# A change to a kernel

A Trainium2 kernel in raw Bass. Each change is traced through the code before it is run; then its result is given, and at the end why.

## The inputs

From the reference program:

~~~python
D_MODEL = 1024
BATCH = 1
SEQ = 256
DEPTH = 2
N_MEM = 256
D_MIX = D_MODEL
CONV_HEADS = 4
CONV_DIM = D_MIX // 4
CONV_WIDTH = 3
REC_HEADS = 4
REC_DIM = D_MIX // 2
REC_HEAD_DIM = REC_DIM // REC_HEADS
REC_EXPAND = 128
REC_FDIM = REC_HEADS * REC_EXPAND
CHUNK = 64
POOL_DIM = D_MIX - CONV_DIM - REC_DIM
POOL_WINDOWS = (2, 4, 8, 16)
POOL_GROUP = POOL_DIM // len(POOL_WINDOWS)
D_IN = 3 * CONV_DIM + 2 * REC_FDIM + 2 * REC_DIM + POOL_DIM
CA_HEADS = 4
CA_HEAD_DIM = D_MODEL // CA_HEADS
D_FF = 2816
ALPHA = (2.0 * DEPTH) ** 0.25
BETA = (8.0 * DEPTH) ** -0.25
LN_EPS = 1e-5
RMS_EPS = 1e-6
DEPTH_2 = 1
PLE_DIM = 256
LRU_WIDTH = D_MODEL
LRU_BLOCKS = 8
LRU_BLOCK = LRU_WIDTH // LRU_BLOCKS
CONV_WIDTH_2 = 4
LRU_C = 8.0
LRU_A_MIN = 0.9
LRU_A_MAX = 0.999
GLA_HEADS = 4
GLA_DK = D_MODEL // 2 // GLA_HEADS
GLA_DV = D_MODEL // GLA_HEADS
GLA_RANK = 16
GLA_TAU = 16.0
GLA_CHUNK = 64
N_EXPERTS = 32
TOP_K = 4
D_FF_2 = D_MODEL
SWIGLU_LIMIT = 7.0
SWIGLU_ALPHA = 1.702
def setup_inputs(seed=0):
    out = dict(first_inputs(seed))
    for name, value in second_inputs(seed + 1).items():
        if name != "x":
            out[name + "_2"] = value
    return out
def setup_inputs(seed=0):
    import zlib
    import numpy as np
    out = dict(_drawn_inputs(seed))
    spreads = {}
    factors = {'rec_norm_g': 4.74,
     'pool_scale': 3.691,
     'ln2_g_2': 8.66,
     'ln2_b_2': 8.146,
     'w_ple_gate_2': 23.656,
     'b_ple_gate_2': 200.0,
     'p_2': 5.97,
     'w_ple_2': 5.932}
    for name, (base, spread) in spreads.items():
        noise = np.random.default_rng([zlib.crc32(name.encode()), seed]).standard_normal(out[name].shape)
        drawn = base * np.exp(spread * noise) if base else spread * noise
        out[name] = __import__('jax').numpy.asarray(drawn.astype(out[name].dtype))
    for name, factor in factors.items():
        out[name] = (out[name] * factor).astype(out[name].dtype)
    return out
~~~

## The kernel

This version passes the check below. Parts that the changes do not touch are left out, as marked.

~~~python
from contextlib import ExitStack, contextmanager
import numpy as np
import concourse.bass as bass
from concourse import mybir
F32 = mybir.dt.float32
F32R = mybir.dt.float32r
U8 = mybir.dt.uint8
ALU = mybir.AluOpType
ACT = mybir.ActivationFunctionType
AX = mybir.AxisListType
P = 128
T = 256
TT = T // P
D = 1024
DT = D // P
LAYERS = 2
FF = 2816
CH = 256
NCH = FF // CH
RING = 12
# ... lines 21 to 26 left out
EXPERTS = 32
TOPK = 4
LIMIT = 7.0
CAP = 64
# ... lines 31 to 43 left out
WH, XH, XL, ML = 6, 9, 10, 11
LNP = {0: KT, 1: PR, 2: KT, 3: IG, "A": IG, "B": IG}
BDOWN, BUPROWS, ROUTER, BEFORE = 5120, TH + 1024, 20000, 20256
EXTRA = (1024, Y, XC, IG, V, R)
# ... lines 48 to 54 stand in the diff
    def __init__(self):
        self.place, self.per = {}, {}
        self.old_place, self.old_per = None, None
        self.slots = {}
# ... lines 59 to 63 left out
    def __init__(self, book, sem, key, unit=1):
        self.book, self.sem, self.key, self.unit = book, sem, key, unit
        self.n, self.loops = 0, []
    def add(self, name):
        self.n += 1
        assert (self.key, name) not in self.book.place, (self.key, name)
        self.book.place[self.key, name] = (self.n, tuple(self.loops))
        return self.sem
    def at(self, name, plus=0, **iters):
        if self.book.old_place is None:
            return 1
        n, loops = self.book.old_place[self.key, name]
        v = plus + n
        for loop in loops:
            per = self.book.old_per[self.key, loop]
            it = iters[loop] if loop in iters else self.book.iters[loop]
            if per and not (isinstance(it, int) and it == 0):
                v = v + it * per
        return v * self.unit
# ... lines 83 to 97 left out
class Fork:
# ... lines 99 to 102 left out
    def end(self, branch, offset):
        for i, ln in enumerate(self.lines):
            self.book.place[ln.key, (self.name, branch)] = (ln.n, ())
            if self.book.old_place is not None:
                ends = [self.book.old_place[ln.key, (self.name, b)][0] for b in ("few", "many")]
                if max(ends) > ln.n:
                    if ln.n > self.start[i]:
                        self.eng.wait_ge(ln.sem, ln.n + offset[i])
                    self.eng.sem_inc(ln.sem, max(ends) - ln.n)
            self.most[i] = max(self.most[i], ln.n)
            ln.n = self.start[i]
    def level(self, branch, ln):
        mark = (self.name, "level")
        self.book.place[ln.key, mark + (branch,)] = (ln.n, ())
        if self.book.old_place is not None:
            most = max(self.book.old_place[ln.key, mark + (b,)][0] for b in ("few", "many"))
            if most > ln.n:
                self.eng.wait_ge(ln.sem, ln.n)
                self.eng.sem_inc(ln.sem, most - ln.n)
# ... lines 122 to 144 left out
def program(nc, book, a):
    book.iters = {}
    with ExitStack() as ctx:
# ... lines 148 to 154 left out
        work_halves, at = {}, 0
# ... lines 156 to 163 left out
        hT = sb("hT", [P, DT, T])
        ident = sb("ident", [P, P])
# ... lines 166 to 183 left out
        ps = ctx.enter_context(nc.psum_tensor("ps", [P, 8, 512], F32))
        loaded = [line(f"loaded{s}", 16) for s in range(RING + len(EXTRA))]
        used = [line(f"used{s}") for s in range(RING + len(EXTRA))]
        emptied = [line(f"emptied{b}") for b in range(8)]
        pe_full = line("pe_full")
        act_done = line("act_done")
        dve_done = line("dve_done")
# ... lines 191 to 206 left out
        def w(off, size, shape=None, **kw):
            v = work[:, off:off + size]
            return v.rearrange(shape, **kw) if shape else v
# ... lines 210 to 220 left out
        xh = ring_halves[XH][:].rearrange("p (k t) -> p k t", k=DT)
        xl = ring_halves[XL][:].rearrange("p (k t) -> p k t", k=DT)
        mh = work_halves[MEMH][:].rearrange("p (k t) -> p k t", k=DT)
        ml = ring_halves[ML][:].rearrange("p (k t) -> p k t", k=DT)
# ... lines 225 to 254 left out
        def before_ln(tag):
            n, L = tag if len(tag) == 2 else (tag[0], 0)
            return {0: ("x",) if L == 0 else (3, L - 1), 1: (0, L), 2: (1, L), 3: (2, L), "A": (3, LAYERS - 1),
                    "B": ("A",)}[n]
        def cell(s):
            return ring[:, s, :] if s < RING else w(EXTRA[s - RING], SLOT)
# ... lines 261 to 266 stand in the diff
        def plain(eng):
            eng.sem_inc(passed, 1)
        block = ctx.enter_context(nc.Block())
        @block.sync
        def _(sp):
            xin = a["x"].rearrange("a (t p) n -> p (a t) n", p=P)
            sp.dma_start(ident[:], a["c_ident"]).then_inc(x_in[0].add("ident"), 16)
# ... lines 274 to 290 left out
            def load_pair(name, second, src):
# ... lines 292 to 305 left out
                elif s == RING + 2:
                    sp.wait_ge(h_ready.sem, h_ready.at(("h", ("A",))))
                    sp.wait_ge(dve_done.sem, dve_done.at("rows"))
                else:
                    sp.wait_ge(pe_full.sem, pe_full.at(("ple", 1, 1)))
                    sp.wait_ge(dve_done.sem, dve_done.at(("y", "g", 3)))
                lo, step = EXTRA[s - RING], EXTRA[s2 - RING] - EXTRA[s - RING]
                dst = w(lo, 2 * step, "p (s n) -> p s n", s=2)[:, :, 0:SLOT]
                sp.dma_start(dst, src.rearrange("p (s n) -> p s n", s=2)).then_inc(loaded[s].sem, 16)
            def columns(wt, c0):
                return wt.rearrange("(k p) n -> p k n", p=P)[:, :, c0:c0 + CH]
# ... lines 317 to 324 left out
            def params():
# ... lines 326 to 338 left out
                for nm, at in COLS_EVEN_ODD.items():
                    sp.dma_start(work[at:at + 4, Y + 384:Y + 640], a[nm].rearrange("a (k n) -> (a k) n", n=CH))\
# ... lines 341 to 351 left out
            def ffn(tag, wg, wu, wd):
# ... lines 353 to 356 left out
                def gate(c):
                    load((tag, "gate", c), g[:, L, :, c * CH:c * CH + CH], "p (k n) -> p k n", k=DT)
                def up(c):
                    load((tag, "up", c), u[:, L, :, c * CH:c * CH + CH], "p (k n) -> p k n", k=DT)
# ... lines 361 to 364 left out
                if tag[0] == "f2":
                    sp.wait_ge(pe_full.sem, pe_full.at(("sc", 3, L)))
# ... lines 367 to 383 left out
            for L in range(LAYERS):
# ... lines 385 to 388 left out
                def win_cols(name, c0):
                    load((name, L), win[:, L, :, c0:c0 + CH], "p (k n) -> p k n", k=DT)
                def full_cols(name, nm, c0):
                    load((name, L), wl(nm)[:, L, :, c0:c0 + CH], "p (k n) -> p k n", k=DT)
# ... lines 393 to 399 left out
                for j in range(4):
                    full_cols(f"ck{j}", "ca_k", CH * j)
# ... lines 402 to 407 left out
                sp.wait_ge(pe_full.sem, pe_full.at(("ms", "r", 1, L)))
                ln_params((1, L), lng, lnb, L * 4 + 1)
                for j in range(4):
                    full_cols(f"cq{j}", "ca_q", CH * j)
# ... lines 412 to 415 left out
            def cols2(name, c0):
                load(name, columns(win2, c0), "p (k n) -> p k n", k=DT)
            for j in range(4):
                cols2(f"xa{j}", CH * j)
            load("glr", win2.rearrange("(k p) n -> p k n", p=P)[:, :, 5120:5136], "p (k n) -> p k n", k=DT)
            for j in range(2):
                cols2(f"q{j}", 2048 + CH * j)
            cols2("k0", 2560)
            load("lrur", a["lru_w_r_2"].rearrange("a g c d -> c (a g) d"), "p (g d) -> p g d", g=8)
            cols2("k1", 2560 + CH)
# ... lines 426 to 434 left out
            for j in range(4):
                cols2(f"go{j}", 4096 + CH * j)
            for j in range(4):
                cols2(f"mb{j}", 6160 + CH * j)
            for j in range(4):
                cols2(f"ga{j}", 1024 + CH * j)
            sp.wait_ge(dve_done.sem, dve_done.at("scan"))
            ln_params(("A",), a["ln1_g_2"], a["ln1_b_2"])
# ... lines 443 to 448 left out
            for j in range(4):
                cols2(f"ma{j}", 5136 + CH * j)
# ... lines 451 to 455 left out
            sp.wait_ge(pe_full.sem, pe_full.at(("O", "g", 3)))
# ... lines 457 to 461 left out
            def expert(i, e):
                for k in range(0, DT, 2):
                    load_pair(weight(i, "u", k), weight(i, "u", k + 1), wup[:, e, k // 2, :])
                for j in range(0, 4, 2):
                    load_pair(weight(i, "d", j), weight(i, "d", j + 1), wdn[:, e, j // 2, :])
            pos[0] = 0
# ... lines 468 to 478 stand in the diff
            for j in range(4):
                load(f"pg{j}", rows(wpg, 2 * j), "p (k n) -> p k n", k=2)
            s = pos[0] % RING
# ... lines 482 to 495 left out
        def _(pe):
            for s in range(RING + len(EXTRA)):
                pe.sem_inc(used[s].sem, 1)
            for b in range(8):
                pe.sem_inc(emptied[b].sem, 1)
            def open_bank(b, name):
                emptied[b].add(name)
                pe.wait_ge(emptied[b].sem, emptied[b].at(name))
            def evacuated(b, name):
                pe.wait_ge(emptied[b].sem, emptied[b].at(name, 1))
# ... lines 506 to 511 left out
            def full(mm, name):
                mm.then_inc(pe_full.add(name), 1)
            def by_columns(name, bank, xhigh=xh, xlow=xl):
# ... lines 515 to 517 left out
                for pt in range(2):
                    for k in range(DT):
                        o = k * CH + pt * P
                        for n, (wt, x) in enumerate(((high, xhigh), (high, xlow), (low, xhigh))):
                            mm = pe.matmul(ps[:, bank, pt * T:pt * T + T], wt[:, o:o + P], x[:, k, :],
                                           start=(k == 0 and n == 0), stop=(k == DT - 1 and n == 2))
# ... lines 524 to 533 left out
            def by_rows(name, lhs, start=False, stop=False, opening=None, t0_event=None):
                pe.wait_ge(lo_done.sem, lo_done.at(name))
                for t in range(TT):
# ... lines 537 to 541 left out
                    if t == 0 and t0_event:
                        full(mm, t0_event)
# ... lines 544 to 546 left out
            def strip(tag, k):
                return bass.ds(CH * (k // 2) + k % 2, P, step=2) if tag[0] == "A" else slice(k * P, k * P + P)
            def transposes(tag, t, src):
# ... lines 550 to 552 left out
                for k in range(DT):
# ... lines 554 to 557 left out
                    mm = pe.transpose(ps[:, b + k // 4, (k % 4) * P:(k % 4) * P + P], src[:, t, strip(tag, k)],
                                      ident[:])
                full(mm, ("T", tag, t))
            def normed(tag, t):
                pe.wait_ge(dve_done.sem, dve_done.at(("hn", tag, t)))
            def turned_copied(tag, t):
                for b in range(2):
                    evacuated(t_bank(tag, t) + b, ("T", tag, t))
            def tail(tag, parts):
# ... lines 567 to 571 left out
                full(mm, ("t0", tag))
# ... lines 573 to 578 left out
            def first_pair(tag, pair):
                (a_name, a_bank), (b_name, b_bank) = pair
                def half(name, bank, t, pts):
                    for pt in pts:
                        for k in range(DT):
                            o = k * CH + pt * P
                            mm = pe.matmul(ps[:, bank, pt * T + t * P:pt * T + t * P + P],
                                           ring[:, slot_of[name], o:o + P], hT[:, k, t * P:t * P + P],
                                           start=(k == 0), stop=(k == DT - 1))
# ... lines 588 to 600 left out
            def whole_columns(name, bank):
                open_bank(bank, name)
                s = arrived(name)
                for pt in range(2):
                    for k in range(DT):
                        mm = pe.matmul(ps[:, bank, pt * T:pt * T + T],
                                       ring[:, s, k * CH + pt * P:k * CH + pt * P + P], hT[:, k, :],
                                       start=(k == 0), stop=(k == DT - 1))
# ... lines 609 to 611 left out
            def ffn(tag, before, after):
# ... lines 613 to 629 left out
                def turn_memory(t):
# ... lines 631 to 634 left out
                    for k in range(DT):
                        mm = pe.transpose(ps[:, b + k // 4, (k % 4) * P:(k % 4) * P + P],
                                          ring[:, s, t * D + k * P:t * D + k * P + P], ident[:])
                    if t == 0:
                        full(mm, ("T", "mem", 0))
                    else:
                        release(mm, "mem")
                for c in range(1, 9):
# ... lines 643 to 645 left out
                    if opening and c == 5:
                        pe.wait_ge(prm.sem, prm.at("all"))
                        open_bank(0, "params")
                        for b, n in enumerate((128, 102, 16)):
                            pe.transpose(ps[:, 0, b * P:b * P + n], work[0:n, Y + b * P:Y + b * P + P],
                                         ident[0:n, 0:n])
                        for r in range(2):
                            mm = pe.transpose(ps[:, 0, 272 + 8 * r:280 + 8 * r],
                                              work[0:8, bass.ds(Y + 384 + r, P, step=2)], ident[0:8, 0:8])
                        full(mm, "params")
# ... lines 656 to 662 left out
            def level(tag, lv):
# ... lines 664 to 668 left out
                if lv == 8:
                    open_bank(6, ("A", tag, lv, 0))
# ... lines 671 to 673 left out
                    full(mm, ("A", tag, lv, 0))
                    return
                for t in range(TT):
                    b = (6 if lv % 2 == 0 else 2) + t
                    open_bank(b, ("A", tag, lv, t))
# ... lines 679 to 761 left out
            def cross_attention(L):
# ... lines 763 to 772 left out
                def turn(hd, bank):
# ... lines 774 to 776 left out
                    for t in range(TT):
                        for mt in range(2):
                            mm = pe.transpose(ps[:, bank, mt * T + t * P:mt * T + t * P + P],
                                              prob[:, t, mt * P:mt * P + P], ident[:])
                    full(mm, ("pT", hd, L))
                def weighted(hd, turned_bank, bank):
                    evacuated(turned_bank, ("pT", hd, L))
# ... lines 784 to 790 left out
                    full(mm, ("co", hd, L))
                def mixed_ready(hd, bank):
                    evacuated(bank, ("co", hd, L))
# ... lines 794 to 830 left out
            for k in range(DT):
                mm = pe.matmul(ps[0:16, 0, 0:T], ring[:, s, k * 16:k * 16 + 16], hT[:, k, :],
                               start=(k == 0), stop=(k == DT - 1))
# ... lines 834 to 837 left out
            def lru(which, js, banks):
                s = arrived("lru" + which)
                for j, b in zip(js, banks):
# ... lines 841 to 845 left out
                    if j < 3:
                        full(mm, ("lru", which, j))
# ... lines 848 to 854 left out
            evacuated(0, "glr")
            s = arrived("glg")
            for j in range(2):
# ... lines 858 to 862 left out
                if j == 0:
                    full(mm, ("zg", 0))
# ... lines 865 to 872 left out
            evacuated(1, "q0")
            evacuated(2, "q1")
            evacuated(3, "k0")
            evacuated(2, "k1")
# ... lines 877 to 882 left out
            for b in range(4, 8):
                evacuated(b, "v")
            outputs(g, 8, w(V, 2048, "p (t n) -> p t n", t=TT))
            by_columns("ga3", 1)
            for j in range(2):
# ... lines 888 to 894 left out
                full(mm, ("ms", "g", j))
# ... lines 896 to 916 left out
            after = ("A",)
# ... lines 918 to 921 left out
            full(mm, ("t0", after))
# ... lines 923 to 928 left out
            def router(t):
# ... lines 930 to 932 left out
                for k in range(DT):
                    mm = pe.matmul(ps[:, 2 * t, 0:32], hT[:, k, t * P:t * P + P], w(ROUTER + k * 32, 32),
                                   start=False, stop=(k == DT - 1))
                full(mm, ("router", t))
            def embedding(t, half):
# ... lines 938 to 942 left out
                full(mm, ("ple", t, half))
# ... lines 944 to 946 left out
            for t in range(TT):
                for kt in range(2):
                    mm = pe.transpose(ps[:, 1, kt * T + t * P:kt * T + t * P + P],
                                      w(PTOK + t * 256 + kt * P, P), ident[:])
            full(mm, "ptok")
            pe.wait_ge(tables.sem, tables.at("all"))
            router(0)
            evacuated(1, "ptok")
# ... lines 955 to 959 left out
            for r in range(4):
                mm = pe.transpose(ps[:, 3, r * P:r * P + P], work[:, bass.ds(BUPROWS + r, P, step=4)], ident[:])
            full(mm, "bup")
# ... lines 963 to 971 left out
            full(mm, "pos")
            embedding(1, 1)
            open_bank(1, "gT")
            pe.wait_ge(dve_done.sem, dve_done.at("gates"))
# ... lines 976 to 990 stand in the diff
            def whole_rows(name, lhs, is_first, is_last, here=False):
                s = slot_of[name] if here else arrived(name)
                for kk in range(2):
                    for t in range(TT):
                        for half in range(2):
                            mm = pe.matmul(ps[:, 4 + 2 * t + half, :], lhs(kk, t),
# ... lines 997 to 1009 stand in the diff
                        lo = half * CAP
                        mm = pe.matmul(ps[:, 4 + 2 * t + half, :], work[lo:lo + CAP, GGT + t * P:GGT + t * P + P],
                                       work[lo:lo + CAP, YS:YS + 512], start=False, stop=False,
                                       skip_group_check=True)
                    if name == "end few":
                        full(mm, (name, t))
                if name != "end few":
                    full(mm, name)
            def few():
# ... lines 1019 to 1026 stand in the diff
                        for x in range(2):
                            for lo, c0 in ((0, 0), (CAP, D)):
                                mm = pe.matmul(ps[lo:lo + CAP, x, :],
                                               work[:, XG + k * CAP:XG + k * CAP + CAP],
                                               cell(s)[:, c0 + 512 * x:c0 + 512 * x + 512],
                                               start=(k == 0), stop=(k == DT - 1))
# ... lines 1033 to 1038 stand in the diff
                    for f in range(4):
                        mm = pe.transpose(ps[:, x, f * P:f * P + P],
                                          gut[:, bass.ds(512 * x + f, P, step=4)], ident[:])
# ... lines 1042 to 1048 stand in the diff
                    full(mm, (ph, "GT"))
                def down(ph):
                    open_bank(3, (ph, "y"))
                    for j in range(4):
# ... lines 1053 to 1056 left out
                        for kk in range(2):
                            f = 2 * j + kk
                            for half in range(2):
                                mm = pe.matmul(ps[half * CAP:half * CAP + CAP, 3, :],
                                               work[:, ACTS + f * CAP:ACTS + f * CAP + CAP],
                                               cell(s)[:, kk * D + half * 512:kk * D + half * 512 + 512],
                                               start=(f == 0), stop=(f == DT - 1))
                        mm.then_inc(used[s].sem, 1)
# ... lines 1065 to 1083 stand in the diff
                def gate_up(ph, j):
                    for what, bank, c0 in (("g", 2 * (j % 2), 0), ("u", 2 * (j % 2) + 1, D)):
                        open_bank(bank, (ph, "all", what, j))
                        for pt in range(2):
                            o = c0 + 512 * (j // 2) + 2 * (j % 2) + pt
                            for k in range(DT):
# ... lines 1090 to 1092 left out
                                mm = pe.matmul(ps[:, bank, pt * T:pt * T + T], cell(s)[:, bass.ds(o, P, step=4)],
                                               hT[:, k, :], start=(k == 0), stop=(k == DT - 1))
                                if (j, what, pt) == (3, "u", 1):
                                    mm.then_inc(used[s].sem, 1)
                        if (j, what) != (3, "u"):
                            full(mm, (ph, "all", what, j))
# ... lines 1099 to 1103 left out
                def expert(ph):
                    gate_up(ph, 0)
                    gate_up(ph, 1)
                    open_acc((ph, "moe"))
                    down(ph, 0)
                    gate_up(ph, 2)
                    down(ph, 1)
# ... lines 1111 to 1121 stand in the diff
                        b = 4 + 2 * t + half
                        open_bank(b, "summed")
                        mm = pe.matmul(ps[:, b, :], ident[:], hn[:, t, half * 512:half * 512 + 512],
                                       start=True, stop=True)
                    full(mm, ("end many", t))
            def gate_biases(branch):
                row = arrived("bpg")
                for b in range(4):
                    open_bank(b, ("pg", branch))
                    o = 512 * (b % 2)
                    mm = pe.matmul(ps[:, b, :], ones[0:1, :], ring[0:1, row, o:o + 512], start=True, stop=False)
                mm.then_inc(used[row].sem, 1)
# ... lines 1134 to 1141 stand in the diff
            n = pe.value_load(most[0:1, 0:1])
            with pe.If(n < CAP + 1):
                few()
                gate_biases("few")
                fork.end("few", [0] * 9)
            with pe.Else():
                many()
                gate_biases("many")
                fork.end("many", [0] * 9)
# ... lines 1151 to 1170 left out
            full(mm, ("pg", 0))
            turned_copied(last, 1)
            for half in range(2):
                for j in range(4):
                    mm = gate_part(1, half, j)
                full(mm, ("pg", 1, half))
        @block.scalar
        def _(act):
            def done(ins, name):
                ins.then_inc(act_done.add(name), 1)
            def mine(name):
                act.wait_ge(act_done.sem, act_done.at(name))
            def copy_out(bank, dst, src=None):
                nc.scalar.copy(dst, ps[:, bank, :] if src is None else src).then_inc(emptied[bank].sem, 1)
            def pe_group(name):
                act.wait_ge(pe_full.sem, pe_full.at(name))
# ... lines 1187 to 1197 left out
            def evac_T(tag, t, gname=None, i=None):
                pe_group(("T", tag, t))
                b = t_bank(tag, t)
                tok = slice(t * P, t * P + P)
                if gname is None:
                    copy_out(b, hT[:, 0:4, tok], ps[:, b, :].rearrange("p (k t) -> p k t", k=4))
# ... lines 1204 to 1216 left out
            def turned_p():
                pe_group("ptok")
                copy_out(1, w(PTURN, 512))
            def ln(tag, gname, i, between=None):
                parts = tail_of(tag)
                for t in range(TT):
# ... lines 1223 to 1228 left out
                    if tag[0] != "A":
# ... lines 1230 to 1232 left out
            def ffn(tag):
# ... lines 1234 to 1244 left out
                def memory_high(t):
                    b = 2 - 2 * t
                    if t == 0:
                        pe_group(("T", "mem", 0))
# ... lines 1249 to 1255 left out
                for c in range(1, 11):
# ... lines 1257 to 1262 left out
                    if opening and c == 5:
                        pe_group("params")
# ... lines 1265 to 1282 left out
            def squares(tag, units):
                for j in range(units // 2):
                    pe_group(("O", tag, j))
                    done(nc.scalar.activation(work[:, PR + 512 * j:PR + 512 * j + 512], ps[:, obank(tag, j), :],
                                              ACT.Square), ("sq", tag, j))
            def roots(names, n, eps, bank=0):
                for j, name in enumerate(names):
                    pe_group(name)
                    nc.scalar.activation(work[:, Q + 512 * j:Q + 512 * j + 512], ps[:, bank + j, :], ACT.Sqrt,
                                         bias=epsc[:, eps:eps + 1], scale=1.0 / n).then_inc(emptied[bank + j].sem, 1)
            def mix(L):
# ... lines 1294 to 1298 left out
                for j in range(2):
                    slot_used(act, (f"rq{j}", L))
                    copy_out(2 + j, work[:, Q + 512 * j:Q + 512 * j + 512])
                    next_high((f"rq{j}", L))
                slot_used(act, ("cc", L))
                copy_out(0, w(CC, 512))
# ... lines 1305 to 1308 left out
                copy_out(0, w(CC, 512))
                next_high(("cb", L))
                slot_used(act, ("pu", L))
                copy_out(1, w(PU, 544, "p (g t) -> p g t", g=2)[:, :, 16:272],
# ... lines 1313 to 1316 left out
                for t in range(TT):
                    copy_out(4 + t, work[:, V + 512 * t:V + 512 * t + 512])
                next_high(("ri1", L))
                act.wait_ge(h_ready.sem, h_ready.at(("h", (0, L))))
                for j in range(4):
                    slot_used(act, (f"ck{j}", L))
                    copy_out(j % 2, work[:, KT + 512 * j:KT + 512 * j + 512])
                    next_high((f"ck{j}", L))
                pe_group(("pool", L))
# ... lines 1326 to 1349 left out
                for t in range(TT):
                    if t == 0:
                        pe_group(("cv", L))
                    else:
                        slot_used(act, ("cv3", L))
                    for half in range(2):
                        copy_out(4 + 2 * t + half, valm[:, t, half * 512:half * 512 + 512])
                next_high(("cv3", L))
                next_high(("wo0", L))
            def cross_attention(L):
                def q_copy(j):
                    slot_used(act, (f"cq{j}", L))
                    copy_out(2 + j % 2, work[:, Q + 512 * j:Q + 512 * j + 512])
# ... lines 1363 to 1371 left out
                def turned(hd, bank):
                    pe_group(("pT", hd, L))
                    copy_out(bank, w(FK + 512 * (hd % 2), 512))
                def mixed_high(hd, bank):
                    pe_group(("co", hd, L))
# ... lines 1377 to 1414 left out
            for j in range(4):
                slot_used(act, f"xa{j}")
                copy_out(j, xa[:, 2 * j:2 * j + 2, 3:259], ps[:, j, :].rearrange("p (g t) -> p g t", g=2))
# ... lines 1418 to 1426 left out
            def k_copy(j):
                slot_used(act, f"k{j}")
                copy_out(3 - j, work[:, K + 512 * j:K + 512 * j + 512])
            def lru_gate(which, js, banks, off, bias):
                for j, b in zip(js, banks):
                    if j < 3:
                        pe_group(("lru", which, j))
# ... lines 1434 to 1458 left out
            for hd in range(HEADS):
                if hd == 0:
                    pe_group(("zg", 0))
# ... lines 1462 to 1478 left out
            for b in range(4, 8):
                t, half = (b - 4) // 2, b % 2
                copy_out(b, work[:, V + t * D + half * 512:V + t * D + half * 512 + 512])
# ... lines 1482 to 1521 left out
            ln(("A",), ("ln1_g_2", "ln1_b_2"), 0, turned_p)
# ... lines 1523 to 1527 left out
            pe_group("bup")
            nc.scalar.copy(w(BUP, 512, "p (i r) -> p r i", r=4), ps[:, 3, :].rearrange("p (r i) -> p r i", r=4))\
                .then_inc(emptied[3].sem, 1)
            def embedded(t, half):
                pe_group(("ple", t, half))
                copy_out(4 + 2 * t + half, w(PLE + t * D + half * 512, 512))
            embedded(0, 0)
            embedded(0, 1)
            embedded(1, 0)
# ... lines 1537 to 1576 stand in the diff
            with act.If(n < CAP + 1):
                few()
                fork.end("few", [0])
            with act.Else():
                many()
                fork.end("many", [0])
# ... lines 1583 to 1595 left out
            pe_group(("pg", 0))
            gate(0, 0)
            gate(0, 1)
            for half in range(2):
                pe_group(("pg", 1, half))
# ... lines 1601 to 1603 left out
        def _(dve):
            v = nc.vector
            links = [0]
            def done(ins, name):
                ins.then_inc(dve_done.add(name), 1)
# ... lines 1609 to 1615 left out
            def pe_group(name):
                dve.wait_ge(pe_full.sem, pe_full.at(name))
# ... lines 1618 to 1630 left out
            def evac_T(tag, t, gname=None, i=None):
                pe_group(("T", tag, t))
# ... lines 1633 to 1647 left out
            def acc_name(tag):
                return {0: ("acc", ("f1", tag[-1])), 1: ("wo", tag[-1]), 2: ("co", tag[-1]),
                        3: ("acc", ("f2", tag[-1])), "A": "w2o"}[tag[0]]
# ... lines 1651 to 1658 left out
            def ln(tag, gname, i, alpha, between=None):
                parts = tail_of(tag)
                dve.wait_ge(h_ready.sem, h_ready.at(("h", before_ln(tag))))
                for t in range(TT):
                    if t == 0:
                        pe_group(("t0", tag))
# ... lines 1665 to 1680 left out
                    if tag[0] != "A":
                        x_low(tag, t)
                if tag[0] != "A":
# ... lines 1684 to 1749 left out
            def factors(tag, lv):
# ... lines 1751 to 1753 left out
                if lv >= 2:
                    pe_group(("A", tag, lv - 1, 1))
# ... lines 1756 to 1764 left out
            def scores_out(tag, lv):
                for t in range(TT):
                    pe_group(("A", tag, lv, t))
# ... lines 1768 to 1771 left out
            def last_scores(tag):
                pe_group(("A", tag, 8, 0))
                v.tensor_copy(w(AX_, 512), ps[:, 6, :]).then_inc(emptied[6].sem, 1)
                bank_empty(6, ("A", tag, 8, 0))
# ... lines 1776 to 1844 left out
            def cross_attention(L):
                def negmax(hd):
                    b = hd % 2
                    pe_group(("sc", hd, L))
# ... lines 1849 to 2004 left out
            def best(t):
                lg, top, at = w(LOGIT + 32 * t, 32), w(TOP + 16 * t, 8), w(TOP + 16 * t + 8, 8)
                chosen = w(CHOSEN + 32 * t, 32)
                pe_group(("router", t))
# ... lines 2009 to 2017 left out
                                                 in1=chosen, op0=ALU.is_equal, op1=ALU.add)
                    if j < TOPK - 1:
                        link(ins)
# ... lines 2021 to 2028 stand in the diff
            dve.wait_ge(lnp_in.sem, lnp_in.at((("A",), 1)))
            done(v.tensor_tensor(h[:, 1, :], hn[:, 1, :], w(LNP["A"], D), ALU.mult), "scaled")
            done(best(1), "chosen")
# ... lines 2032 to 2042 left out
            done(v.tensor_tensor(h[:, 1, :], h[:, 1, :], w(LNP["A"] + D, D), ALU.add), "rows")
            pe_group("pos")
# ... lines 2045 to 2055 left out
            def at_expert(i, at, n=1):
                return work[:, bass.ds(i + at, n)] if not isinstance(i, int) else work[:, at + i:at + i + n]
            def of_expert(i, o):
                return [at_expert(i, at + 32 * o) for at in (POS, CHOSEN, GATES)]
            def select(i, name):
                for t in range(TT):
                    pos, chosen, _ = of_expert(i, t)
                    ins = v.tensor_scalar(w(GS + t * CAP, CAP), w(IOTA, CAP), pos, chosen, ALU.is_equal, ALU.mult)
                ins.then_inc(sel_ready.add(name), 1)
            select(0, "sel0")
            def few():
                def expert(ph, e):
                    dve.wait_ge(pe_full.sem, pe_full.at((ph, "gut", 0), -1))
# ... lines 2069 to 2075 stand in the diff
                    for x in range(2):
                        pe_group((ph, "gut", x))
                        bg, bu = (at_expert(e * 16, BUP + o + 4 * x, 4).rearrange("p (f o) -> p f o", o=1)
                                  .broadcast_to([P, 4, CAP]) for o in (0, 8))
                        gh, uh = (w(o + 256 * x, 256) for o in (GH, UH))
                        tiles = lambda ap: ap.rearrange("p (f c) -> p f c", f=4)
                        gu = ps[:, x, :].rearrange("p (f c) -> p f c", f=4)
                        link(v.tensor_tensor(tiles(gh), gu[:, :, 0:CAP], bg, ALU.add))
                        done(v.tensor_scalar(gh, gh, LIMIT, None, ALU.min), (ph, "gh", x))
                        v.tensor_tensor(tiles(uh), gu[:, :, CAP:P], bu, ALU.add).then_inc(emptied[x].sem, 1)
                        bank_empty(x, (ph, "gut", x))
                        link(v.tensor_scalar(uh, uh, LIMIT, -LIMIT, ALU.min, ALU.max))
                        link(v.scalar_tensor_tensor(out=uh, in0=uh, scalar=1.0, in1=gh, op0=ALU.add, op1=ALU.mult))
# ... lines 2089 to 2099 stand in the diff
                mine("rows")
                biases_out()
                def swish(ph, e, j):
# ... lines 2103 to 2106 left out
                    pe_group((ph, "all", "g", j))
                    for kk in range(2):
                        ins = v.tensor_scalar(gh[:, kk * T:kk * T + T], ps[:, g, kk * T:kk * T + T],
                                              at_expert(e * 16, BUP + 2 * j + kk), LIMIT, ALU.add, ALU.min)
                    ins.then_inc(emptied[g].sem, 1)
                    if j < 3:
                        pe_group((ph, "all", "u", j))
                    else:
                        slot_used(dve, weight(ph, "u", DT - 1))
                    for kk in range(2):
                        ins = v.tensor_scalar(uh[:, kk * T:kk * T + T], ps[:, g + 1, kk * T:kk * T + T],
                                              at_expert(e * 16, BUP + 8 + 2 * j + kk), LIMIT, ALU.add, ALU.min)
# ... lines 2119 to 2125 left out
                def expert(ph, e):
                    for j in range(4):
                        swish(ph, e, j)
                    slot_used(dve, weight(ph, "d", 3))
                    for t in range(TT):
                        for half in range(2):
                            b = 4 + 2 * t + half
                            x = hn[:, t, half * 512:half * 512 + 512]
                            v.scalar_tensor_tensor(out=x, in0=ps[:, b, :], scalar=at_expert(e, GATES + 32 * t),
# ... lines 2135 to 2145 stand in the diff
                few()
                fork.end("few", [0])
            with dve.Else():
                many()
                fork.end("many", [0])
# ... lines 2151 to 2171 left out
            dve.wait_ge(h_ready.sem, h_ready.at(("h", ("A",))))
            pe_group(("end few", 0))
            joined(0)
            statistics(0)
            pe_group(("end few", 1))
# ... lines 2177 to 2198 left out
        def _(pool):
            g = nc.gpsimd
            def done(ins, name):
                ins.then_inc(pool_done.add(name), 1)
# ... lines 2203 to 2206 left out
            def residual(tag):
                at = LNP[tag[0]]
                pool.wait_ge(lnp_in.sem, lnp_in.at((tag, 1)))
                if tag[0] not in ("A", "B"):
                    pool.wait_ge(dve_done.sem, dve_done.at(("xlow", tag, 1)))
                for t in range(1 if tag[0] == "A" else TT):
# ... lines 2213 to 2215 left out
                    if t == 1 or tag[0] == "A":
# ... lines 2217 to 2220 left out
            pool.sem_inc(h_ready.add(("h", ("x",))), 1)
# ... lines 2222 to 2259 left out
                pool.wait_ge(emptied[j % 2].sem, emptied[j % 2].at(f"mb{j}", 1))
                x = gob[:, 512 * j:512 * j + 512]
                done(g.tensor_tensor(x, x, work[:, TH + 512 * (j % 2):TH + 512 * (j % 2) + 512], ALU.mult), ("mb", j))
# ... lines 2263 to 2269 stand in the diff
_SHAPES = {}
_INS = ['x', 'mem', 'ffn1_gate', 'ffn1_up', 'ffn1_down', 'w_in', 'conv_w', 'rec_lb', 'rec_norm_g', 'pool_w',
        'pool_scale', 'w_out', 'ca_q', 'ca_k', 'ca_v', 'ca_o', 'ffn2_gate', 'ffn2_up', 'ffn2_down', 'ln_g', 'ln_b',
# ... lines 2273 to 2275 left out
def constants():
# ... lines 2277 to 2285 left out
    return {"c_ident": np.eye(P, dtype=np.float32), "c_mask": mask,
            "c_moe": np.stack([(s < t).astype(np.float32), np.broadcast_to((t % CAP).astype(np.float32), (P, P))], 1),
# ... lines 2288 to 2303 left out
~~~

## The check

Each version is built for the chip and then run in the instruction-level simulator with its race detector on. The run must end, and the outputs must be finite and agree with the reference within bounds. A version can fail by a data race, a semaphore race, a deadlock, NaN or inf, wrong values, a read of memory that it has not written, or a refusal by the build. The simulator fills memory that was never written with NaN and refuses most reads of bytes that still belong to an earlier tile. The race detector takes semaphore waits and drains, with what follows from them, as order. Queue order serves between TensorE's matmuls and transposes, except in the row-tile case below; on another engine it does not order a compute instruction's write after an earlier compute instruction's read, whatever the distance. It also counts as data races, when nothing orders them, two engines on one PSUM bank and 32-partition quadrant, reads included; two matmuls from different row tiles of one tiling mode into one bank and quadrant; and two Pool instructions in which different Q7 cores both read or both write the same 16 partitions, the cores being counted from each operand's start partition. A wait on an engine's compute instruction covers its earlier compute instructions. Most reads of SBUF or PSUM bytes last written under another tensor's name are refused, padding included.

## Change 1, to the kernel above

~~~diff
--- before.py
+++ after.py
@@ -48,7 +48,7 @@
 CELLS = (6, 7, 8, 9, 10, 11, 0, 1, 12, 13, 2, 3, 4, 5, 14, 15, 16, 17)
 TURN = len(CELLS) // 6
 TURNS = (EXPERTS - 2) // TURN
-TAIL = (TURN, TURN + 1)
+HEAD, LAST = 0, TURN + 1
 PTOK, PTURN, PLE = AA, AA + 512, TH
 FIRST_PAIR = WH
 class Book:
@@ -261,6 +261,7 @@
         def weight(i, what, k):
             return ("moe", i, what, k)
         gut = hT[:].rearrange("p k t -> p (k t)")
+        rows_of = gut[:, 1024:1536]
         def slot_used(eng, name, plus=0, **iters):
             s = slot_of[name]
             eng.wait_ge(used[s].sem, used[s].at(name, plus + 1, **iters))
@@ -468,11 +469,11 @@
             sp.wait_ge(dve_done.sem, dve_done.at(("y", "g", 3)))
             sp.dma_start(work[0:32, BDOWN:BDOWN + 1024], a["b_down_2"].rearrange("a e n -> (a e) n"))\
                 .then_inc(bias_in.add("bdown"), 16)
+            expert(HEAD, 0)
             with counted(book, sp, "e", TURNS, loaded + used) as e:
-                for i in range(TURN):
+                for i in range(1, LAST):
                     expert(i, e * TURN + i)
-            for i in TAIL:
-                expert(i, TURN * TURNS + i - TURN)
+            expert(LAST, EXPERTS - 1)
             pos[0], size[0] = 0, RING
             load("bpg", a["b_ple_gate_2"], None, part=1)
             wpg = a["w_ple_gate_2"].rearrange("a k n -> (a k) n")
@@ -976,15 +977,16 @@
             for t in range(TT):
                 mm = pe.transpose(ps[0:32, 1, t * P:t * P + P], work[:, GATES + t * 32:GATES + t * 32 + 32], ident[:])
             full(mm, "gT")
-            def expert_biases():
+            def expert_biases(branch):
                 evacuated(1, "gT")
                 pe.wait_ge(bias_in.sem, bias_in.at("bdown"))
                 for t in range(TT):
                     for half in range(2):
-                        open_bank(4 + 2 * t + half, "bd")
+                        open_bank(4 + 2 * t + half, ("bd", branch))
                         mm = pe.matmul(ps[:, 4 + 2 * t + half, :], work[0:32, GT + t * P:GT + t * P + P],
                                        work[0:32, BDOWN + half * 512:BDOWN + half * 512 + 512], start=True, stop=True)
-                full(mm, "bd")
+                if branch == "many":
+                    full(mm, "bd")
             def open_acc(name):
                 for b in range(4, 8):
                     open_bank(b, name)
@@ -997,13 +999,13 @@
                                            cell(s)[:, kk * D + half * 512:kk * D + half * 512 + 512],
                                            start=(is_first and kk == 0), stop=(is_last and kk == 1))
                 mm.then_inc(used[s].sem, 1)
-            def gather(name):
+            def gather_rows(name):
                 open_bank(2, name)
-                for k in range(DT):
-                    for t in range(TT):
-                        mm = pe.matmul(ps[:, 2, k * CAP:k * CAP + CAP], h[:, t, strip(("A",), k)],
-                                       work[:, GS + t * CAP:GS + t * CAP + CAP], start=(t == 0), stop=(t == TT - 1))
-                mm.then_inc(pe_full.add(name), 1)
+                for t in range(TT):
+                    for half in range(2):
+                        mm = pe.matmul(ps[half * CAP:half * CAP + CAP, 2, :], work[:, GS + t * CAP:GS + t * CAP + CAP],
+                                       h[:, t, half * 512:half * 512 + 512], start=(t == 0), stop=(t == TT - 1))
+                full(mm, name)
             def combine(name):
                 for t in range(TT):
                     for half in range(2):
@@ -1019,8 +1021,6 @@
                 def gate_up(ph):
                     for x in range(2):
                         open_bank(x, (ph, "gu", x))
-                    copied = (ph, "GT") if ph == TAIL[-1] else (ph, "xg")
-                    pe.wait_ge(emptied[2].sem, emptied[2].at(copied))
                     for k in range(DT):
                         name = weight(ph, "u", k)
                         s = arrived(name) if k % 2 == 0 else slot_of[name]
@@ -1033,6 +1033,13 @@
                             if k == DT - 1 and x == 0:
                                 full(mm, (ph, "gu", 0))
                         mm.then_inc(used[s].sem, 1)
+                def rows_turned(name, turned_name):
+                    evacuated(2, name)
+                    open_bank(0, turned_name)
+                    for b in range(4):
+                        mm = pe.transpose(ps[:, 0, b * P:b * P + P],
+                                          rows_of[:, bass.ds(CH * (b // 2) + b % 2, P, step=2)], ident[:])
+                    full(mm, turned_name)
                 def turned(ph, x):
                     pe.wait_ge(emptied[x].sem, emptied[x].at((ph, "gu", x), 1))
                     emptied[x].add((ph, "gut", x))
@@ -1042,7 +1049,7 @@
                     full(mm, (ph, "gut", x))
                 def gates_turned(ph):
                     open_bank(2, (ph, "GT"))
-                    if ph == TAIL[-1]:
+                    if ph == LAST:
                         pe.wait_ge(dve_done.sem, dve_done.at("last gates"))
                     for t in range(TT):
                         mm = pe.transpose(ps[:, 2, t * P:t * P + P], work[:, GG + t * P:GG + t * P + P], ident[:])
@@ -1065,19 +1072,25 @@
                 def expert(ph):
                     gate_up(ph)
                     turned(ph, 0)
-                    if ph != TAIL[-1]:
+                    if ph != LAST:
                         pe.wait_ge(sel_ready.sem, sel_ready.at((ph, "sel")))
-                        gather((ph, "xg"))
+                        gather_rows((ph, "xg"))
                     turned(ph, 1)
-                    combine((ph, "back"))
+                    if ph == HEAD:
+                        expert_biases("few")
+                    else:
+                        combine((ph, "back"))
+                    if ph != LAST:
+                        rows_turned((ph, "xg"), (ph, "xgt"))
                     gates_turned(ph)
                     down(ph)
+                rows_turned("xg0", "xgt0")
+                expert(HEAD)
                 with counted(book, pe, "few", TURNS, emptied + [pe_full], "e"):
-                    for i in range(TURN):
+                    for i in range(1, LAST):
                         expert(i)
-                for i in TAIL:
-                    expert(i)
-                evacuated(3, (TAIL[-1], "y"))
+                expert(LAST)
+                evacuated(3, (LAST, "y"))
                 fork.level("few", pe_full)
                 combine("end few")
             def many():
@@ -1111,11 +1124,12 @@
                     gate_up(ph, 3)
                     down(ph, 2)
                     down(ph, 3)
+                expert_biases("many")
+                expert(HEAD)
                 with counted(book, pe, "many", TURNS, emptied + [pe_full], "e"):
-                    for i in range(TURN):
+                    for i in range(1, LAST):
                         expert(i)
-                for i in TAIL:
-                    expert(i)
+                expert(LAST)
                 fork.level("many", pe_full)
                 for t in range(TT):
                     for half in range(2):
@@ -1134,8 +1148,7 @@
             pe.wait_ge(h_ready.sem, h_ready.at(("h", ("A",))))
             pe.wait_ge(dve_done.sem, dve_done.at("rows"))
             pe.wait_ge(sel_ready.sem, sel_ready.at("sel0"))
-            gather("xg0")
-            expert_biases()
+            gather_rows("xg0")
             pe.wait_ge(dve_done.sem, dve_done.at("most"))
             lines = emptied + [pe_full]
             fork = Fork(book, pe, "experts", lines)
@@ -1537,40 +1550,49 @@
             pe_group("gT")
             nc.scalar.copy(work[0:32, GT:GT + T], ps[0:32, 1, 0:T]).then_inc(emptied[1].sem, 1)
             embedded(1, 1)
-            pe_group("xg0")
-            copy_out(2, w(XG, 512))
             def few():
+                def columns_back(name):
+                    pe_group(name)
+                    copy_out(0, w(XG, 512, "p (x b c) -> p b x c", x=2, b=4),
+                             ps[:, 0, :].rearrange("p (b x c) -> p b x c", b=4, x=2))
                 def expert(ph):
                     pe_group((ph, "gu", 0))
                     copy_out(0, gut[:, 0:512])
                     slot_used(act, weight(ph, "u", DT - 1))
                     copy_out(1, gut[:, 512:1024])
-                    if ph != TAIL[-1]:
+                    if ph != LAST:
                         pe_group((ph, "xg"))
-                        copy_out(2, w(XG, 512))
+                        copy_out(2, rows_of)
                     for x in range(2):
                         act.wait_ge(dve_done.sem, dve_done.at((ph, "gh", x)))
                         done(nc.scalar.activation(w(SG + 256 * x, 256), w(GH + 256 * x, 256), ACT.Sigmoid,
                                                   scale=SIG_ALPHA), (ph, "sig", x))
+                    if ph != LAST:
+                        columns_back((ph, "xgt"))
                     pe_group((ph, "GT"))
                     nc.scalar.copy(w(GGT, 256), ps[:, 2, 0:256]).then_inc(emptied[2].sem, 1)
                     slot_used(act, weight(ph, "d", 3))
                     copy_out(3, w(YS, 512))
+                pe_group("xg0")
+                copy_out(2, rows_of)
+                columns_back("xgt0")
+                expert(HEAD)
                 with counted(book, act, "few", TURNS, [act_done], "e"):
-                    for i in range(TURN):
+                    for i in range(1, LAST):
                         expert(i)
-                for i in TAIL:
-                    expert(i)
+                expert(LAST)
             def many():
                 def expert(ph):
                     for j in range(4):
                         act.wait_ge(emptied[2 * (j % 2)].sem, emptied[2 * (j % 2)].at((ph, "all", "g", j), 1))
                         done(nc.scalar.activation(w(SG, 512), w(GH, 512), ACT.Sigmoid, scale=SIG_ALPHA), (ph, "sg", j))
+                pe_group("xg0")
+                act.sem_inc(emptied[2].sem, 1)
+                expert(HEAD)
                 with counted(book, act, "many", TURNS, [act_done], "e"):
-                    for i in range(TURN):
+                    for i in range(1, LAST):
                         expert(i)
-                for i in TAIL:
-                    expert(i)
+                expert(LAST)
             act.wait_ge(dve_done.sem, dve_done.at("most"))
             fork = Fork(book, act, "experts", [act_done])
             n = act.value_load(most[0:1, 0:1])
@@ -2021,8 +2043,6 @@
                 return ins
             def first_half():
                 dve.wait_ge(tables.sem, tables.at("all"))
-                v.memset(w(GGT, 256), 0.0)
-                done(v.memset(w(YS, 512), 0.0), "clear")
             ln(("A",), ("ln1_g_2", "ln1_b_2"), 0, ALPHA2, first_half)
             link(best(0))
             mine(("hn", ("A",), 1))
@@ -2069,7 +2089,7 @@
                     for t in range(TT):
                         pos, _, gate = of_expert(e, t)
                         ins = v.tensor_scalar(w(GG + t * P, P), w(IOTA, P), pos, gate, ALU.is_equal, ALU.mult)
-                    if ph == TAIL[-1]:
+                    if ph == LAST:
                         done(ins, "last gates")
                     else:
                         select(e + 1, (ph, "sel"))
@@ -2089,11 +2109,11 @@
                         dve.wait_ge(act_done.sem, act_done.at((ph, "sig", x)))
                         done(v.tensor_tensor(w(ACTS + 256 * x, 256), uh, w(SG + 256 * x, 256), ALU.mult),
                              (ph, "acts", x))
+                expert(HEAD, 0)
                 with counted(book, dve, "few", TURNS, [dve_done, sel_ready], "e") as e:
-                    for i in range(TURN):
+                    for i in range(1, LAST):
                         expert(i, e * TURN + i)
-                for i in TAIL:
-                    expert(i, TURN * TURNS + i - TURN)
+                expert(LAST, EXPERTS - 1)
             def many():
                 pe_group("bd")
                 dve.wait_ge(h_ready.sem, h_ready.at(("h", ("A",))))
@@ -2135,11 +2155,11 @@
                                                    in1=x, op0=ALU.mult, op1=ALU.add).then_inc(emptied[b].sem, 1)
                     for b in range(4, 8):
                         bank_empty(b, (ph, "moe"))
+                expert(HEAD, 0)
                 with counted(book, dve, "many", TURNS, [dve_done], "e") as e:
-                    for i in range(TURN):
+                    for i in range(1, LAST):
                         expert(i, e * TURN + i)
-                for i in TAIL:
-                    expert(i, TURN * TURNS + i - TURN)
+                expert(LAST, EXPERTS - 1)
             fork = Fork(book, dve, "experts", [dve_done])
             n = dve.value_load(most[0:1, 0:1])
             with dve.If(n < CAP + 1):
@@ -2263,7 +2283,7 @@
             residual(("A",))
 LOGIT, CHOSEN, GATES, GT, POS, GS, GG, TOP = 0, 64, 128, 192, 448, 640, 768, 20512
 IOTA = BEFORE + P
-BUP, GGT, XG, YS, ACTS = 3072, 3584, 4096, 4608, 5120
+BUP, ACTS, XG, YS, GGT = 3072, 3584, 4096, 4608, 5120
 GH, UH, SG = 6144, 6656, 7168
 ACTT, SGB = 3584, 11776
 GUT = ACTT
~~~

### Trace

1. The diff, hunk by hunk.
- `TAIL` becomes `HEAD, LAST = 0, TURN + 1`.
- `rows_of = gut[:, 1024:1536]` names columns of `hT`.
- The sync loads run `HEAD`, a loop over i = 1..3, then `LAST`.
- `expert_biases(branch)` renames its openings of banks 4-7 and signals only in "many".
- `gather_rows` makes token rows in bank 2.
- `gate_up` loses its wait on `emptied[2]`.
- `rows_turned` transposes into bank 0.
- `expert` takes a new order, with the biases in `HEAD`.
- The biases move into the branches.
- Act copies `rows_of`, then `XG`; in "many" it only increments `emptied[2]`.
- DVE loses the `GGT`/`YS` memsets.
- DVE loops are re-cut.
- `ACTS` and `GGT` swap places.

2. Loop and ring. Each expert loads 8 "u" and 4 "d" cells, 12 of 18, so `TURN` = 3 and `TURNS` = (32-2)//3 = 10. HEAD is expert 0; trip e loads 3e+1..3e+3; the middle trip e=5 does 16, 17, 18; the last does 28, 29, 30; LAST does 31. Start positions are 0 for HEAD, 12, 6, 0 in the loop, and 12 for LAST. A trip advances 36, a multiple of 18, so slots agree on every trip. `select(e + 1, ...)` runs up to expert 31, and LAST makes none. The unprinted first-load waits in `load_pair` cannot be judged.

3. Is the new `XG` layout the old one? `gather_rows` puts h column half·512+n of token slot c on partition half·64+c, column n. Transpose b takes columns 256(b//2)+b%2+2p, so bank 0 column b·128+half·64+c holds h column 256(2·half+b//2)+b%2+2p. That is `strip(("A",), k)` with k = 4·half+b. `columns_back` writes it to x·256+b·64+c = k·64+c. It agrees. The copy has three free dimensions on ScalarE, with fp32 out of PSUM, which is legal. The largest index in `rows_of` is 257+254 = 511.

4. Does `gather_rows` damage its own accumulation? The order is t=0 half 0, t=0 half 1, both `start=True`, then t=1 for both. Half 0 writes partitions 0-63 and half 1 writes 64-127. The Trainium skill's PSUM page states that `first_mm` clears bits over the bank and only the quadrants written, so half 1 leaves half 0's bits. K is 128 in both, so there is one row tile. N=512 fp32 fills one bank.

5. Who may still use `hT` when Act writes `rows_of`? Act first waits `pe_group("xg0")`; PE issued every router matmul before `gather_rows("xg0")`, and the wait covers those. Later copies wait `(ph, "xg")`, behind the previous `rows_turned`. Columns 0:1024 belong to the `gut` copies and do not overlap. "many", which reads `hT` in `gate_up`, never writes `rows_of`.

6. What did the removed `emptied[2]` wait protect? It ordered Act's `XG` and `GGT` copies before PE reads.
- `XG`: `columns_back` increments `emptied[0]`, and the next `open_bank(0, (ph, "gu", 0))` waits for exactly that. HEAD is covered through "xgt0".
- `GGT` and `YS` for `combine`: for phases 1..3, `open_bank(2, (ph, "xg"))` needs the previous GT copy, which covers `GGT`, and `turned(ph, 0)` waits for Act's copy of bank 0, issued after the previous `YS` copy. LAST makes no gather, so is its `combine` exposed? `turned(LAST, 0)` waits for Act's copy of bank 0 into `gut`. Act issues that after the previous `GGT` and `YS` copies, and a wait on an Act instruction covers earlier ones. Ordered.

7. Bank 0 by hand, for one phase: "gu" emptied by Act, "gut" by DVE, "xgt" by Act. `open_bank(0, (ph, "xgt"))` waits for DVE's `uh` operation, whose increment covers the earlier `gh` read. Three openings per phase, two in LAST. Any cycle? Act's sigmoids need DVE's `gh`, which needs PE's `gut` 1; PE issues that before `rows_turned`. PE needs Act's `rows_of` copy, which precedes the sigmoids. No cycle appears.

8. The fork counts. Few bank 0: "xgt0" 1 + 31·3 + 2 + "pg" 1 = 97. Many: 64 + 1 = 65. `fork.end("many", ...)` therefore waits for a value that opening "pg" already met, then increments by 32. Older Act waits on this semaphore have lower values that DVE had reached by then, so nothing waits wrongly. Banks 4-7: few opens 1, many 1+32+1 = 34; few adds 33, as it did before with the bias opening outside. Its extra wait is at the value that `open_bank` already saw. `pe_full` grows to six signals per few phase against seven in many; `level` computes the gap from placements.

9. Biases in few. They follow `turned(HEAD, 1)`, with `start=True` in banks 4-7, after `evacuated(1, "gT")` and `bias_in`. The first `combine` is now phase 1, using expert 0's `YS` and `GGT`, both written in HEAD. So the removed memsets leave no unwritten read. Expert 30 is added in LAST and 31 in "end few". Row tiles: bias K=32 and combine K=64 share banks 4-7; between them stands the xgt, `columns_back`, `open_bank(0)` round trip, which orders completion.

10. The address swap. `GGT` now covers 5120..5376, over `BDOWN`. Act writes it only after `(HEAD, "GT")`, issued after the bias matmuls. `ACTS` at 3584..4096 lies between `BUP` (ends 3584) and `XG` (starts 4096). DVE writes it behind `(ph, "gut", x)`, hence after the previous `down`. In "many", DVE starts with `pe_group("bd")`, so scratch over `BDOWN` cannot be early.

11. DVE's wait `at((ph, "gut", 0), -1)` still names "gu" 0, since no signal was inserted between them; that covers the earlier reads of `GG` and `GS`. In "many", Act's `sem_inc(emptied[2])` follows "xg0" and replaces the missing copy, so bank 2 opens.

12. Remaining names: "bd" as an `emptied` name and "clear" as a `dve_done` name no longer exist. No printed line looks them up; the body of `biases_out` is left out, so it cannot be checked.

13. Weighing: no fault is found. The riskiest access is LAST's `combine` reading `GGT` without the old wait, closed by `turned(LAST, 0)` waiting on the later Act copy. The remaining doubt lies in unprinted lookups. The forecast is a pass.

Verdict before the run: it passes the check (chance of passing: 85 in 100).

### Result

The version passed the check. It also gave the right result on a Trainium2 chip.

## Why change 1 passed

A near version failed with a data race:

~~~text
RaceCondition: Single-core race (core 0)
WRITE(work) without proper synchronization with prior op READ(work) which is PE instruction #9309, but this WRITE is only synchronized with PE instructions through #9302.
Prior Instruction I-11075 :  PE Matmult wait:S[emptied6]>=32 out=[dt.float32@ps_set+3072:[[4096, 128], [1, 512]]] in=[dt.float32@work_set+5120:[[20804, 32], [1, 512]], dt.float32@work_set+320:[[20804, 32], [1, 128]]] start_tensor_calc=True stop_tensor_calc=True tile_size=(32, 128) tile_position=(0, 0) 
[cut]
~~~

From that version to this one:

~~~diff
--- before.py
+++ after.py
@@ -2284,5 +2284,5 @@
 LOGIT, CHOSEN, GATES, GT, POS, GS, GG, TOP = 0, 64, 128, 192, 448, 640, 768, 20512
 IOTA = BEFORE + P
-BUP, GGT, XG, YS, ACTS = 3072, 3584, 4096, 4608, 5120
+BUP, ACTS, XG, YS, GGT = 3072, 3584, 4096, 4608, 5120
 GH, UH, SG = 6144, 6656, 7168
 ACTT, SGB = 3584, 11776
~~~

The easiest place to break was the column range of `BDOWN` (5120 to 6144) once `expert_biases("few")` moved into `HEAD`, behind `turned(ph, 1)`. Before the change the biases were issued ahead of the branch, so any DVE wait on a `gut` signal covered them.

In the near version `ACTS` was 5120. DVE writes `w(ACTS + 256 * x, 256)` after `pe_group((ph, "gut", x))` and Act's sigmoid. Neither wait covers matmuls that PE issues after `turned(ph, 1)`.

The message names the read: `work_set+5120` on 32 partitions, `work_set+320` (`GT` 192 plus 128), `ps_set+3072` (bank 6). That is the bias matmul for t = 1, half 0. The part of the message shown does not name the writer. The two versions differ only in the places of `ACTS` and `GGT`, and of these only `ACTS` lay at 5120 in the near version, so the writer is DVE's `acts`. The gap from PE #9302 to #9309 fits the write for `x = 0`, if separate waits are not counted: Act's sigmoid follows its wait on `(ph, "xg")`, after which PE issues the four transposes of `turned(ph, 1)` and the bias matmuls of banks 4, 5 and 6.

The passing line is `BUP, ACTS, XG, YS, GGT = 3072, 3584, 4096, 4608, 5120`. `ACTS` now fills 3584 to 4096, clear of the biases. `GGT` lies over `BDOWN`, but Act writes it only after `pe_group((ph, "GT"))`, and in `HEAD` PE issues `gates_turned(ph)` after the biases.

The rule is the check's: a wait on an engine's compute instruction covers its earlier compute instructions, not later ones. The passing version was right on a chip; the near version on a chip is not run.

The trace in hindsight. Step 10 decided it: it put `GGT` over `BDOWN` behind `(HEAD, "GT")` and `ACTS` clear at 3584 to 4096. The final step instead ranked LAST's `combine` as the riskiest access; the near run shows the address swap was the tight spot.

Step 8 is false in "six signals per few phase": `HEAD` gives six (`gu` 0, `gut` 0, `xg`, `gut` 1, `xgt`, `GT`), phases 1 to 3 give seven, since `combine((ph, "back"))` also signals, and LAST gives five, having `back` but no `xg` or `xgt`. The fork does not depend on it, since `level` uses placements.

Step 5 rested on left-out lines for the second router call. Steps 2 and 12 left the unprinted parts of `load_pair` and `biases_out` open; the pass shows no fault there in this run.

To carry over. When reads of a scratch range are moved later on one engine, check each buffer that shares those columns: its writer's wait must cover the moved reads, as a signal on the last of them or on a later compute instruction of that engine does, not merely name a signal from the same phase.
